# A change to a kernel

A Trainium2 kernel in raw Bass. Each change is traced through the code before it is run; then its result is given, and at the end why.

## The inputs

From the reference program:

~~~python
D_MODEL = 1024
BATCH = 1
SEQ = 2048
DEPTH = 1
DEC_BATCH = 8
DEC_SEQ = 8
PAST_LEN = 16384
PAGE_SIZE = 128
PLE_DIM = 256
MIX_WIDTH = D_MODEL
POOL_WIDTH = MIX_WIDTH // 2
POOL_WINDOWS = (2, 4, 8, 16)
POOL_GROUPS = len(POOL_WINDOWS)
POOL_GROUP_DIM = POOL_WIDTH // POOL_GROUPS
POOL_BUF = max(POOL_WINDOWS) - 1
GLA_VDIM = MIX_WIDTH - POOL_WIDTH
GLA_HEADS = 4
GLA_HEAD_V = GLA_VDIM // GLA_HEADS
GLA_KDIM = GLA_VDIM // 2
GLA_HEAD_K = GLA_KDIM // GLA_HEADS
GLA_GATE_RANK = 16
GLA_GATE_NORMALIZER = 16.0
GLA_CHUNK = 64
D_FF = 2816
CONV_W = 3
CONV_BUF = CONV_W - 1
EPS = 1e-6
SPLIT_IDX = (
    POOL_WIDTH,
    POOL_WIDTH + GLA_KDIM,
    POOL_WIDTH + 2 * GLA_KDIM,
    POOL_WIDTH + 2 * GLA_KDIM + GLA_VDIM,
    POOL_WIDTH + 2 * GLA_KDIM + GLA_VDIM + GLA_GATE_RANK,
)
IN_PROJ_DIM = SPLIT_IDX[-1] + GLA_VDIM
kernel_name = "pool_gla_hybrid_decode_step"
_drawn_inputs = setup_inputs
def setup_inputs(seed: int = 0) -> dict:
    key = jax.random.key(seed)
    ks = list(jax.random.split(key, 32))
    ctr = [0]
    def nrm(shape, scale):
        kk = ks[ctr[0]]
        ctr[0] += 1
        return jax.random.normal(kk, shape, jnp.float32) * scale
    def gain(shape):
        return 1.0 + nrm(shape, 0.02)
    Ld = (DEPTH,)
    return {
        "x_prompt": nrm((BATCH, SEQ, D_MODEL), 1.0),
        "x_sample": nrm((DEC_BATCH, DEC_SEQ, D_MODEL), 1.0),
        "state_pool": nrm(Ld + (DEC_BATCH, POOL_BUF, POOL_WIDTH), 1.0),
        "state_gla": nrm(Ld + (DEC_BATCH, GLA_HEADS, GLA_HEAD_K, GLA_HEAD_V), 1.0),
        "state_conv": nrm(Ld + (DEC_BATCH, CONV_BUF, D_FF), 1.0),
        "p_prompt": nrm(Ld + (BATCH, SEQ, PLE_DIM), 1.0),
        "p_sample": nrm(Ld + (DEC_BATCH, DEC_SEQ, PLE_DIM), 1.0),
        "g_pre_mix": gain(Ld + (D_MODEL,)),
        "w_in": nrm(Ld + (D_MODEL, IN_PROJ_DIM), D_MODEL ** -0.5),
        "w_gk2": nrm(Ld + (GLA_GATE_RANK, GLA_KDIM), GLA_GATE_RANK ** -0.5),
        "b_gk2": nrm(Ld + (GLA_KDIM,), 0.02),
        "w_pool": nrm(Ld + (POOL_GROUPS, POOL_GROUP_DIM, POOL_GROUP_DIM), POOL_GROUP_DIM ** -0.5),
        "pool_scale": gain(Ld + (POOL_WIDTH,)),
        "gla_norm": gain(Ld + (GLA_HEAD_V,)),
        "w_o": nrm(Ld + (MIX_WIDTH, D_MODEL), MIX_WIDTH ** -0.5),
        "g_post_mix": gain(Ld + (D_MODEL,)),
        "g_pre_ffn": gain(Ld + (D_MODEL,)),
        "w_up": nrm(Ld + (D_MODEL, 2 * D_FF), D_MODEL ** -0.5),
        "w_conv": nrm(Ld + (CONV_W, D_FF), CONV_W ** -0.5),
        "b_conv": nrm(Ld + (D_FF,), 0.02),
        "w_down": nrm(Ld + (D_FF, D_MODEL), D_FF ** -0.5),
        "g_post_ffn": gain(Ld + (D_MODEL,)),
        "w_ple": nrm(Ld + (PLE_DIM, D_MODEL), PLE_DIM ** -0.5),
        "w_ple_gate": nrm(Ld + (D_MODEL, D_MODEL), D_MODEL ** -0.5),
    }
def setup_inputs(seed=0):
    import zlib
    import numpy as np
    out = dict(_drawn_inputs(seed))
    spreads = {}
    factors = {'b_gk2': 6.265,
     'pool_scale': 4.401,
     'gla_norm': 6.177,
     'g_post_mix': 3.602,
     'g_pre_ffn': 2.809,
     'b_conv': 5.246,
     'g_post_ffn': 4.94}
    for name, (base, spread) in spreads.items():
        noise = np.random.default_rng([zlib.crc32(name.encode()), seed]).standard_normal(out[name].shape)
        drawn = base * np.exp(spread * noise) if base else spread * noise
        out[name] = __import__('jax').numpy.asarray(drawn.astype(out[name].dtype))
    for name, factor in factors.items():
        out[name] = (out[name] * factor).astype(out[name].dtype)
    return out
~~~

## The kernel

This version passes the check below. Parts that the changes do not touch are left out, as marked.

~~~python
from contextlib import ExitStack
import itertools
import concourse.bass as bass
from concourse import mybir
F32 = mybir.dt.float32
F32R = mybir.dt.float32r
U8 = mybir.dt.uint8
ALU = mybir.AluOpType
ACT = mybir.ActivationFunctionType
P = 128
D = 1024
KD = D // P
# ... lines 13 to 16 left out
HEADS, KDIM, VDIM = 4, 64, 128
# ... lines 18 to 25 left out
TILES = ((0, 256, NS), (256, 384, 0), (640, 384, 0), (1024, 384, 0), (1408, 384, 0), (1792, 256, 0))
NT = len(TILES)
LAST = NT - 1
TM = 384
CM = TM // P
ZM = 16 + 256 + 24 * NSEQ
GM = 2 + TM
W_IN_UNITS = ([768, 896] + [512, 640] + [None] * 4 + [P * j for j in range(4)] + [1552 + P * j for j in range(4)])
V_COL = 1024
GLOW_COL = 1536
DOWN_PARTS = ((0, 8), (8, 7), (15, 7))
# ... lines 37 to 42 stand in the diff
BUILT = 9 + 3 + 3 + 4 * len(LEVELS) + 3 + (1 + 1) + 5 + (1 + 3) + (1 + 7) + (1 + 15)
C_GAINS, C_TAPS, C_BCONV, C_SCALE, C_BGK, C_GHEAD = 0, 32, 104, 128, 136, 144
C_GK, C_GLOW, C_POOL, C_ALL = 152, 408, 664, 1176
def chunks(t):
    return TILES[t][1] // P
def pieces(t):
    return chunks(t) + (TILES[t][2] > 0)
def plan():
    units, outs, ticks = [], [], []
    def ple(t, s):
        units.append((t, "ple", s))
# ... lines 54 to 94 left out
    t, kind, m = unit
    return t == LAST and (kind == "in" and m % 2 == 1 or kind == "gate" and m >= 3)
UNITS, OUTS, TICKS = plan()
KEPT_NO = {unit[1:]: j for j, unit in enumerate(unit for unit in UNITS if unit[0] == 0 and unit[1] in ("in", "gate", "o"))}
KEEP_LO = [unit[0] == 0 and unit[1:] in KEPT_NO for unit in UNITS]
FOLDED = [unit[0] == 0 and unit[1] == "o" for unit in UNITS]
LOADS_BOTH = [unit[0] > 0 and unit[1] == "o" for unit in UNITS]
NATIVE = [unit[0] == LAST and unit[1] == "gate" and unit[2] < 2 for unit in UNITS]
LOADS_LO = [unit[0] > 0 and unit[1:] in KEPT_NO and not made_again(unit) and not native
            for unit, native in zip(UNITS, NATIVE)]
HIS_MADE = list(itertools.accumulate(not native and not both for native, both in zip(NATIVE, LOADS_BOTH)))
LOS_MADE = list(itertools.accumulate(not loaded and not native for loaded, native in zip(LOADS_LO, NATIVE)))
UNIT_NO = {name: n for n, name in enumerate(UNITS)}
OUT_NO = {name: n for n, name in enumerate(OUTS)}
TICK_NO = {name: n for n, name in enumerate(TICKS)}
class Signal:
    def __init__(self, sem, counts, step=1):
        self.sem, self.step, self.seen = sem, step, 0
        self.first = [sum(counts[:t]) for t in range(len(counts) + 1)]
    def did(self, instruction, t, j=0):
        assert self.seen == self.first[t] + j, (self.seen, self.first, t, j)
        self.seen += 1
        instruction.then_inc(self.sem, self.step)
    def did_two(self, instruction, t, j):
        assert self.seen == self.first[t] + j, (self.seen, self.first, t, j)
        self.seen += 2
        instruction.then_inc(self.sem, 2 * self.step)
    def at(self, t, j=0):
        assert t >= 0
        return self.sem, (self.first[t] + j + 1) * self.step
# ... lines 125 to 127 left out
    def did(self, instruction):
        self.n += 1
        instruction.then_inc(self.sem, 1)
    def now(self):
        return self.sem, self.n
def hybrid_layer(nc, x_feat, p_feat, z_feat, g_feat, state_gla, packed,
# ... lines 134 to 136 left out
    with ctx:
# ... lines 138 to 144 left out
        def at(name, shape, offset, dtype=F32):
            return nc.alloc_sbuf_tensor_at(name, shape, dtype, offset=offset)
# ... lines 147 to 196 left out
        h_hi = own("h_hi", [P, KD, TM], F32R)
        h_at = region(KD * TM)
        h_lo = at("h_lo", [P, KD, TM], h_at, F32R)
# ... lines 200 to 210 left out
        outT = mixer.put("outT", [P, HEADS, TM])
        ogT = mixer.put("ogT", [P, HEADS, TM])
# ... lines 213 to 217 left out
        out_sq = at("out_sq", [P, HEADS, TM], A_at)
        v_at = mixer.next
        v_tok = mixer.put("v_tok", [P, CM, HEADS * P])
        kd_at = mixer.next
        kd_tok = mixer.put("kd_tok", [P, CM, 2, P])
        after = Space(opnd_at, 2 * 2 * TM + 2 * 2 * CM * 64)
# ... lines 224 to 259 left out
        sq = at("sq", [P, 2, TM], sq_at)
# ... lines 261 to 264 left out
        total = own("total", [P, TM])
# ... lines 266 to 275 left out
        def signal(name, counts=1, step=1):
            return Signal(sem(name), [counts] * NT if isinstance(counts, int) else counts, step)
# ... lines 278 to 284 left out
        x_loaded, p_loaded = signal("x_loaded", [0] + [1] * LAST, 16), signal("p_loaded", 1, 16)
        states_loaded, s_loaded = sem("states_loaded"), sem("s_loaded")
        y_stored = signal("y_stored", 3, 16)
        others_stored = sem("others_stored")
        x_squared, x_added = signal("x_squared", KD), signal("x_added", KD - 1)
        x_summed, x_rooted, h_made = signal("x_summed"), signal("x_rooted"), signal("h_made", KD)
        h_hi_made, h_lo_made = signal("h_hi_made", KD), signal("h_lo_made", KD)
        glow_made, glow_copied, gk_made = signal("glow_made"), signal("glow_copied"), signal("gk_made")
        gk_abs_read, gk_logged, gk_min_made = signal("gk_abs_read"), signal("gk_logged"), signal("gk_min_made")
        cum_made = signal("cum_made", 2)
        qk_made, diag_made, diag_taken = signal("qk_made"), signal("diag_made"), signal("diag_taken")
        gap_made, decayed, operands = signal("gap_made", 7), signal("decayed", 7), signal("operands", 7)
        scored, taken = signal("scored", 7), signal("taken", 7)
        opnd_cleared = signal("opnd_cleared", 4)
        kd_gap_made, kd_decayed, cum_decayed = signal("kd_gap_made"), signal("kd_decayed"), signal("cum_decayed")
        kd_made, qb_made, kd_turned, kd_copied = signal("kd_made"), signal("qb_made"), signal("kd_turned"), signal("kd_copied")
        state_summed, state_made = signal("state_summed", per_chunk), signal("state_made", per_chunk)
        chunk_out, chunk_copied = signal("chunk_out", per_chunk), signal("chunk_copied", per_chunk)
        small_begun = sem("small_begun")
        small_out, small_copied, masked_kd = sem("small_out"), sem("small_copied"), sem("masked_kd")
# ... lines 305 to 311 stand in the diff
        windows_made, z_saved = signal("windows_made", POOLG), signal("z_saved")
        u_made = signal("u_made", POOLG)
        o_squared, o_added, o_summed, o_rooted = signal("o_squared", KD), signal("o_added", KD - 1), signal("o_summed"), signal("o_rooted")
        mixed_made, x_mixed = signal("mixed_made", KD), signal("x_mixed", KD)
        f_hi_made, f_lo_made = signal("f_hi_made", KD), signal("f_lo_made", KD)
        f_squared, f_added, f_summed, f_rooted = signal("f_squared", KD), signal("f_added", [0] + [KD - 1] * LAST), signal("f_summed", [0] + [1] * LAST), signal("f_rooted")
        first_f_taken = sem("first_f_taken")
        past_put, past_saved = signal("past_put", NF), signal("past_saved", NF)
        tap2_made, tap1_made, tap0_made = signal("tap2_made", NF), signal("tap1_made", NF), signal("tap0_made", NF)
        gelu_made, gelu_scaled = signal("gelu_made", NF), signal("gelu_scaled", NF)
        y_hi_made, y_lo_made = signal("y_hi_made", NF), signal("y_lo_made", NF)
        d_squared, d_added, d_summed, d_rooted = signal("d_squared", KD), signal("d_added", KD - 1), signal("d_summed"), signal("d_rooted")
        ffn_made = signal("ffn_made", KD)
        x_done = signal("x_done", KD)
        xg_hi_made, xg_lo_made = signal("xg_hi_made", KD), signal("xg_lo_made", KD)
        p_hi_made, p_lo_made = signal("p_hi_made"), signal("p_lo_made")
        gated, y_added = signal("gated", KD), signal("y_added", KD)
        def width(t):
            return TILES[t][1] + TILES[t][2]
# ... lines 331 to 348 left out
            return ap[begin:begin + P * parts * width(t)].rearrange("(p k c) -> p k c", p=P, k=parts)
        def state_no(t, c):
            return (sum(per_chunk[:t]) + c) % 4
        def out_bank(name):
            n = OUT_NO[name]
            return n % GBANKS, n // GBANKS
        def evacuated(name):
            bank, before = out_bank(name)
            return emptied[bank], before + 1
        def level_whole(ap, h, t):
# ... lines 359 to 365 stand in the diff
            return ple_end[:, :] if m == KD - 1 else ple[:, m % 4, :]
        def landing(n):
            return landed[n % SLOTS], 16 * sum(1 + LOADS_LO[k] for k in range(n % SLOTS, n + 1, SLOTS))
        def keeping(n):
            return kept[n % SLOTS], 16 * sum(KEEP_LO[k] + FOLDED[k] for k in range(n % SLOTS, n + 1, SLOTS))
        def tick(name):
            return ticks, TICK_NO[name] + 1
        def end_tick(unit):
            t, kind, m = unit
            if (kind, m) == ("in", 7):
# ... lines 376 to 381 left out
        def _(sp):
# ... lines 383 to 390 left out
            def keep_los(n):
                for k in range(keep_next[0], n + 1):
                    if FOLDED[k]:
                        sp.wait_ge(hi_made, HIS_MADE[k])
                        sp.dma_start(kept_hi[UNITS[k][2]], exact(w_hi[k % SLOTS][:, :, :])).then_inc(kept[k % SLOTS], 16)
                    if KEEP_LO[k]:
                        sp.wait_ge(lo_made, LOS_MADE[k])
                        sp.dma_start(kept_lo[KEPT_NO[UNITS[k][1:]]], exact(w_lo[k % SLOTS][:, :, :])).then_inc(
                            kept[k % SLOTS], 16)
                keep_next[0] = n + 1
            def load_unit(n):
                unit = UNITS[n]
                if n >= SLOTS:
                    keep_los(n - SLOTS + 1)
                    sp.wait_ge(*end_tick(UNITS[n - SLOTS]))
# ... lines 406 to 446 left out
            for n in range(SLOTS, len(UNITS)):
                t, kind, m = UNITS[n]
# ... lines 449 to 491 left out
        def _(pool):
# ... lines 493 to 522 left out
            for h in range(HEADS):
# ... lines 524 to 535 left out
            for t in range(NT):
# ... lines 537 to 552 left out
                for g, w in enumerate(WINDOWS):
                    pool.wait_ge(*evacuated((t, "in", 8 + g)))
# ... lines 555 to 557 left out
                    while h < w:
# ... lines 559 to 561 left out
                            left, k = left + 1, 2 * k
                        dst = win[g] if left % 2 else win_spare
                        pool.wait_ge(*adds.now())
                        last = pool.tensor_tensor(dst[:, 2 * h - 1:zw], src[:, 2 * h - 1:zw], src[:, h - 1:zw - h], ALU.add)
                        if 2 * h < w:
                            adds.did(last)
                        src, h = dst, 2 * h
                    windows_made.did(last, t, g)
                if small(t):
                    tail = Z[:, :, 16 + np_:].rearrange("p g (s t) -> p s t g", t=24)
                    for s in range(NSEQ):
# ... lines 573 to 578 stand in the diff
                        pool.wait_ge(*tap0_made.at(t, f - 2))
                        pool.wait_ge(*past_saved.at(t, f - 2))
                    else:
                        pool.wait_ge(*f_lo_made.at(t, KD - 1))
                        if t:
                            pool.wait_ge(*past_saved.at(t - 1, NF - 1))
                    last = pool.tensor_copy(x[:, 0:2], g_past[:, :, f])
                    if small(t):
                        xs = x[:, 2 + np_:2 + np_ + 10 * NSEQ].rearrange("p (s t) -> p s t", t=10)
                        last = pool.tensor_copy(xs[:, :, 0:2], g_state[:, :, :, f])
                    past_put.did(last, t, f)
                    pool.wait_ge(*past_put.at(t, f))
                    pool.wait_ge(*evacuated((t, "up", 2 * f)))
# ... lines 592 to 596 left out
        def _(act):
            logs = Chain(sem("logs"))
            hi_next = [0]
            def make_hi(n):
                for k in range(hi_next[0], min(n + 1, len(UNITS))):
                    one_hi(k)
                hi_next[0] = max(hi_next[0], n + 1)
            def one_hi(n):
                if n < len(UNITS) and FOLDED[n]:
# ... lines 606 to 608 left out
                    act.wait_ge(folds_made, UNITS[n][2] + 1)
                    act.activation(w_hi[s][:, 0:POOLG, :].rearrange("p k c -> p (k c)"), X[fold_bank(n)][:, :],
                                   ACT.Copy).then_inc(hi_made, 1)
                elif n < len(UNITS) and not NATIVE[n] and not LOADS_BOTH[n]:
                    s, parts = n % SLOTS, parts_of(UNITS[n])
# ... lines 614 to 643 left out
            def h_split(t, m):
                act.wait_ge(*h_made.at(t, m))
                h = h_full if t else h_first
                h_hi_made.did(act.activation(h_hi[:, m, 0:width(t)], h[:, m, 0:width(t)], ACT.Copy), t, m)
# ... lines 648 to 662 left out
            def evacuate_in(t, m):
# ... lines 664 to 675 left out
                elif m >= 12:
                    last = act.activation(ogT[:, m - 12, 0:w], G[b][:, 0:w], ACT.Silu)
                elif m >= 2:
# ... lines 679 to 706 left out
            def copy_out(t, c):
                first = 0 if c % 2 else 3
                act.wait_ge(*chunk_out.at(t, c))
                for b in range(2):
                    last = act.activation(outT[:, b:HEADS:2, cols(c)],
                                          X[first + b][:, 0:2 * P].rearrange("p (d c) -> p d c", c=P), ACT.Copy)
                chunk_copied.did(last, t, c)
            def copy_small_out(t):
                act.wait_ge(small_out, 1)
                for b in range(2):
                    last = act.activation(outT[:, b:HEADS:2, prompt(t):width(t)],
                                          X[3 + b][:, 0:2 * NS].rearrange("p (d c) -> p d c", c=NS), ACT.Copy)
                last.then_inc(small_copied, 1)
            def square_out(t):
                act.wait_ge(*chunk_copied.at(t, chunks(t) - 1))
                last = act.activation(out_sq[:, :, 0:prompt(t)], outT[:, :, 0:prompt(t)], ACT.Square)
                if not small(t):
                    out_squared.did(last, t)
            def square_small_out(t):
                act.wait_ge(small_copied, 1)
                out_squared.did(act.activation(out_sq[:, :, prompt(t):width(t)], outT[:, :, prompt(t):width(t)], ACT.Square), t)
            def pool_split(t, g):
                act.wait_ge(*u_made.at(t, g))
                act.wait_ge(*tick((t, "in", 15)))
                last = act.activation(h_hi[:, g, 0:prompt(t)], win[g][:, 16:16 + prompt(t)], ACT.Copy)
                if small(t):
                    last = act.activation(h_hi[:, g, prompt(t):width(t)].rearrange("p (s t) -> p s t", t=SLEN),
                                          of_samples(win[g], t)[:, :, 16:24], ACT.Copy)
                pool_hi_made.did(last, t, g)
            def root_heads(t):
# ... lines 737 to 743 stand in the diff
                act.wait_ge(*tick((t, "o", m)))
                square(G[b], sq, total, t, m, o_squared, o_added)
                act.activation(mixed[:, m, 0:width(t)], G[b][:, 0:width(t)], ACT.Copy).then_inc(emptied[b], 1)
            def root_o(t):
                act.wait_ge(*o_summed.at(t))
                o_rooted.did(root(rms, X[4], t), t)
            def f_split(t, m):
                w = width(t)
                act.wait_ge(*x_mixed.at(t, m))
                f_hi_made.did(act.activation(h_hi[:, m, 0:w], xr[t % 2][:, m, 0:w], ACT.Copy, scale=gains[:, 2, m:m + 1]), t, m)
            def f_square(t, m):
                square(xr[t % 2][:, m, :], sq, total, t, m, f_squared, f_added)
# ... lines 756 to 758 left out
            def conv_gelu(t, f):
                x, c, np_, w = gx[f % 2], cg[f % 2], prompt(t), width(t)
                tap, bias = taps[:, 2, f:f + 1], bias_conv[:, f:f + 1]
                act.wait_ge(*evacuated((t, "up", 2 * f)))
                act.wait_ge(*past_put.at(t, f))
                if f >= 2:
                    act.wait_ge(*evacuated((t, "up", 2 * f - 3)))
# ... lines 766 to 775 left out
            def y_split(t, f):
                act.wait_ge(*evacuated((t, "up", 2 * f + 1)))
# ... lines 778 to 781 left out
            def evacuate_down(t, m):
# ... lines 783 to 787 left out
                square(G[b], sq, total, t, m, d_squared, d_added)
# ... lines 789 to 795 left out
            def p_split(t):
                act.wait_ge(*p_loaded.at(t))
                act.wait_ge(*evacuated((t, "up", 2 * NF - 1)))
# ... lines 799 to 811 left out
            def finish(n):
                t, kind, m = UNITS[n]
                if kind == "in":
                    evacuate_in(t, m)
                elif kind == "o":
                    evacuate_o(t, m)
                elif kind == "gate":
                    evacuate_gate(t, m)
                elif kind == "down" and m % 3 == 2:
# ... lines 821 to 833 left out
            for n, (t, kind, m) in enumerate(UNITS):
# ... lines 835 to 882 left out
                if (kind, m) == ("gate", 1) and t < LAST:
                    for h in range(HEADS):
# ... lines 885 to 888 left out
                if (kind, m, t) == ("o", 0, 0):
# ... lines 890 to 894 left out
                    for h in range(HEADS):
# ... lines 896 to 908 left out
                if kind == "up":
                    f = m // 2
                    if m == 0:
                        if t == 0:
                            root_o(t)
                            make_hi(n + 3)
                            for k in range(KD):
                                f_split(t, k)
                                first_square(xr[0][:, k, :], sq, total, k, f_squared, first_f_taken)
# ... lines 918 to 922 left out
                    elif m:
                        y_split(t, f - 1)
                if kind == "down":
# ... lines 926 to 940 left out
                    elif m == 2:
# ... lines 942 to 954 left out
            finish(len(UNITS) - 1)
        @block.vector
        def _(dve):
# ... lines 958 to 962 left out
            def make_lo(n):
                for k in range(lo_next[0], min(n + 1, len(UNITS))):
                    one_lo(k)
                lo_next[0] = max(lo_next[0], n + 1)
            def one_lo(n):
                if n < len(UNITS) and FOLDED[n]:
# ... lines 969 to 975 left out
                elif n < len(UNITS) and not LOADS_LO[n] and not NATIVE[n]:
                    s, parts = n % SLOTS, parts_of(UNITS[n])
# ... lines 978 to 980 left out
            def add_square(t, m, start, ring, squared, added):
# ... lines 982 to 985 left out
                added.did(dve.tensor_tensor(start[:, 0:w], start[:, 0:w], ring[:, m % 2, 0:w], ALU.add), t, m - 1)
            def add_x(t, m):
                add_square(t, m, total_x, sq_x, x_squared, x_added)
            def add_o(t, m):
                add_square(t, m, total, sq, o_squared, o_added)
            def add_d(t, m):
                add_square(t, m, total, sq, d_squared, d_added)
            def norm_x(t, m):
# ... lines 994 to 997 left out
                h_made.did(dve.scalar_tensor_tensor(h[:, m, 0:w], xr[t % 2][:, m, 0:w], gains[:, 0, m:m + 1],
                                                    rms_x[:, 0:w], ALU.mult, ALU.mult), t, m)
            def h_rest(t, m):
# ... lines 1001 to 1006 left out
                h_lo_made.did(dve.tensor_tensor(h_lo[:, m, 0:w], h[:, m, 0:w], exact(h_hi[:, m, 0:w]),
                                                ALU.subtract), t, m)
            def least_gate(t):
# ... lines 1010 to 1012 left out
                for d in range(2):
                    last = dve.tensor_scalar(gk_min[:, d, 0:w], X[d][:, 0:w], bias_gk[:, d:d + 1], 0.0, ALU.add, ALU.min)
                gk_min_made.did(last, t)
            def sum_gate(t):
# ... lines 1017 to 1020 left out
                for d in range(2):
                    going = keep_small if small(t) else keep
                    cum_made.did(dve.tensor_tensor_scan(cum[:, d, 0:w], going[:, 0:w], gk_min[:, d, 0:w], 0.0,
                                                        ALU.mult, ALU.add), t, d)
# ... lines 1025 to 1031 left out
            def make_operand(t, n):
# ... lines 1033 to 1039 left out
                dve.tensor_tensor(level_view(opnd[n % 4], h, t, 0), level_view(kT, h, t, 0),
                                  level_view(gap[n % 2], h, t, 0), ALU.mult)
                out = queries[n % 4][:, :, 0:w // 2].rearrange("p d (n h) -> p d n h", h=h)
                operands.did(dve.tensor_tensor(out, level_view(qT, h, t, 1), level_view(gap[n % 2], h, t, 1), ALU.mult), t, n)
            def make_qk(t):
                w = width(t)
                for m in range(4):
                    dve.wait_ge(*evacuated((t, "in", m)))
                qk_made.did(dve.tensor_tensor(qk[:, :, 0:w], qT[:, :, 0:w], kT[:, :, 0:w], ALU.mult), t)
            def take_diag(t):
# ... lines 1050 to 1052 left out
                for b in range(2):
                    diag = sums[:, b, 0:nc_].unsqueeze(2).broadcast_to([P, nc_, P])
                    eye = ident[:, :].rearrange("p (o c) -> p o c", o=1).broadcast_to([P, nc_, P])
                    last = dve.tensor_tensor(A[:, b, 0:nc_, :], eye, diag, ALU.mult)
                    if small(t):
                        diag = sums[0:NS, b, nc_:nc_ + 2].unsqueeze(2).broadcast_to([NS, 2, NS])
                        eye = ident[0:NS, 0:NS].rearrange("p (o c) -> p o c", o=1).broadcast_to([NS, 2, NS])
                        last = dve.tensor_tensor(A_s[:, b, :, :], eye, diag, ALU.mult)
# ... lines 1061 to 1088 left out
            def decayed_kq(t):
                w = width(t)
                dve.wait_ge(*kd_decayed.at(t))
                kd_made.did(dve.tensor_tensor(gap[1][:, :, 0:w], gap[1][:, :, 0:w], kT[:, :, 0:w], ALU.mult), t)
                dve.wait_ge(*cum_decayed.at(t))
                qb_made.did(dve.tensor_tensor(qT[:, :, 0:w], qT[:, :, 0:w], cum[:, :, 0:w], ALU.mult), t)
            def next_state(t, c):
# ... lines 1096 to 1099 left out
                elif t:
                    dve.wait_ge(*state_made.at(t - 1, chunks(t - 1) - 1))
                col = P * c + P - 1
                for d in range(2):
                    for b in range(2):
                        r = head_rows(b)
                        last = dve.scalar_tensor_tensor(new[r, d, :], old[r, d, :], cum[r, d, col:col + 1],
                                                        X[c][r, 256 * d + P * b:256 * d + P * b + P], ALU.mult, ALU.add)
                state_made.did(last, t, c)
            def mask_kd():
                dve.wait_ge(*kd_copied.at(0))
                kd = kd_tok[0:NS, 2, :, :].rearrange("p d (o k) -> p o (d k)", o=1)
                for s in range(NSEQ):
                    last = dve.tensor_scalar(kd_m[:, s, :], kd_tok[0:NS, 2, :, :].rearrange("p d k -> p (d k)"),
                                             of_seq[:, s:s + 1], None, ALU.mult)
                last.then_inc(masked_kd, 1)
            def next_small_state(k):
# ... lines 1117 to 1120 left out
                for d in range(2):
                    for b in range(2):
                        r = head_rows(b)
                        last = dve.scalar_tensor_tensor(S_s[r, s, d, :], S_s[r, s, d, :], cum[r, d, col:col + 1],
                                                        X[k % 4][r, 256 * d + P * b:256 * d + P * b + P],
                                                        ALU.mult, ALU.add)
                last.then_inc(small_state, 1)
            def make_u(t, g):
# ... lines 1129 to 1132 left out
                if t == 0:
                    chain(dve.tensor_tensor(x[:, 16:32], x[:, 16:32], edge[:, g, :], ALU.mult))
                    dve.tensor_tensor(x[:, 16:32], x[:, 16:32], z[:, 16:32], ALU.subtract)
                    first = 32
                last = dve.scalar_tensor_tensor(x[:, first:16 + np_], x[:, first:16 + np_], 1.0 / w, z[:, first:16 + np_],
                                                ALU.mult, ALU.subtract)
                if small(t):
                    xs = of_samples(x, t)[:, :, 16:24]
                    last = dve.scalar_tensor_tensor(xs, xs, 1.0 / w, of_samples(z, t)[:, :, 16:24], ALU.mult, ALU.subtract)
                u_made.did(last, t, g)
            def scale_pool_rows():
                dve.wait_ge(tables_loaded, 16)
                dve.tensor_tensor(w_pool, w_pool, scale_pool.unsqueeze(2).broadcast_to([P, POOLG, P]),
                                  ALU.mult).then_inc(pool_scaled, 1)
            def pool_rest(t, g):
                np_, w = prompt(t), width(t)
                dve.wait_ge(*pool_hi_made.at(t, g))
                dve.wait_ge(*u_made.at(t, g))
                last = dve.tensor_tensor(h_lo[:, g, 0:np_], win[g][:, 16:16 + np_], exact(h_hi[:, g, 0:np_]), ALU.subtract)
                if small(t):
                    last = dve.tensor_tensor(h_lo[:, g, np_:w].rearrange("p (s t) -> p s t", t=SLEN),
# ... lines 1154 to 1172 stand in the diff
                w = width(t)
                x = mixed[:, m, 0:w]
                dve.wait_ge(*o_rooted.at(t))
                mixed_made.did(dve.scalar_tensor_tensor(x, x, gains[:, 1, m:m + 1], rms[:, 0:w], ALU.mult, ALU.mult), t, m)
            def add_mixed(t, m):
                w = width(t)
                x = xr[t % 2][:, m, 0:w]
                dve.wait_ge(*mixed_made.at(t, m))
                x_mixed.did(dve.tensor_tensor(x, x, mixed[:, m, 0:w], ALU.add), t, m)
            def f_rest(t, m):
                w = width(t)
                dve.wait_ge(*f_hi_made.at(t, m))
                dve.wait_ge(*x_mixed.at(t, m))
                f_lo_made.did(dve.scalar_tensor_tensor(h_lo[:, m, 0:w], xr[t % 2][:, m, 0:w], gains[:, 2, m:m + 1],
                                                       exact(h_hi[:, m, 0:w]), ALU.mult, ALU.subtract), t, m)
            def add_f(t, m):
                add_square(t, m, total, sq, f_squared, f_added)
            def norm_step(t, s):
                if s < KD:
                    norm_mixed(t, s)
# ... lines 1193 to 1199 stand in the diff
                b, _n = out_bank((t, "up", 2 * f))
                dve.wait_ge(*tick((t, "up", 2 * f)))
                if f == 0:
                    dve.wait_ge(*f_rooted.at(t))
                else:
                    if f >= 2:
                        dve.wait_ge(*tap2_made.at(t, f - 2))
                        dve.wait_ge(*past_saved.at(t, f - 2))
                last = dve.tensor_tensor(x[:, 2:2 + np_], G[b][:, 0:np_], rms_up[:, 0:np_], ALU.mult)
                if small(t):
                    xs = x[:, 2 + np_:2 + np_ + 10 * NSEQ].rearrange("p (s t) -> p s t", t=10)
                    last = dve.tensor_tensor(xs[:, :, 2:10], G[b][:, np_:w].rearrange("p (s t) -> p s t", t=SLEN),
                                             rms_up[:, np_:w].rearrange("p (s t) -> p s t", t=SLEN), ALU.mult)
                last.then_inc(emptied[b], 1)
            def add_taps(t, f):
                x, c, np_, w = gx[f % 2], cg[f % 2], prompt(t), width(t)
                for k in (1, 0):
                    dve.wait_ge(*(tap2_made if k else tap1_made).at(t, f))
                    tap = taps[:, k, f:f + 1]
                    last = dve.scalar_tensor_tensor(c[:, 0:np_], x[:, k:k + np_], tap, c[:, 0:np_], ALU.mult, ALU.add)
                    if small(t):
                        xs = x[:, 2 + np_:2 + np_ + 10 * NSEQ].rearrange("p (s t) -> p s t", t=10)[:, :, k:k + SLEN]
                        cs = c[:, np_:w].rearrange("p (s t) -> p s t", t=SLEN)
                        last = dve.scalar_tensor_tensor(cs, xs, tap, cs, ALU.mult, ALU.add)
                    (tap1_made if k else tap0_made).did(last, t, f)
            def gate_up(t, f):
# ... lines 1226 to 1228 left out
                gelu_scaled.did(dve.tensor_tensor(c[:, 0:w], c[:, 0:w], rms_up[:, 0:w], ALU.mult), t, f)
                dve.wait_ge(*gelu_scaled.at(t, f))
                dve.wait_ge(*tick((t, "up", 2 * f + 1)))
                dve.tensor_tensor(yf[f % 2][:, 0:w], c[:, 0:w], G[b][:, 0:w], ALU.mult).then_inc(emptied[b], 1)
            def y_rest(t, f):
                w = width(t)
                dve.wait_ge(*y_hi_made.at(t, f))
                dve.wait_ge(*evacuated((t, "up", 2 * f + 1)))
                y_lo_made.did(dve.tensor_tensor(y_lo[:, f, 0:w], yf[f % 2][:, 0:w], exact(y_hi[:, f, 0:w]),
                                                ALU.subtract), t, f)
            def norm_ffn(t, m):
# ... lines 1240 to 1242 left out
                ffn_made.did(dve.scalar_tensor_tensor(x, x, gains[:, 3, m:m + 1], rms[:, 0:w], ALU.mult, ALU.mult), t, m)
            def add_ffn(t, m):
                x = xr[t % 2][:, m, 0:width(t)]
                dve.wait_ge(*ffn_made.at(t, m))
                x_done.did(dve.tensor_tensor(x, x, ffn_out[:, m, 0:width(t)], ALU.add), t, m)
            def add_two_ffn(t, m):
                x, two = xr[t % 2][:, m:m + 2, 0:width(t)], slice(m, m + 2)
                dve.wait_ge(*ffn_made.at(t, m + 1))
                x_done.did_two(dve.tensor_tensor(x, x, ffn_out[:, two, 0:width(t)], ALU.add), t, m)
# ... lines 1252 to 1267 left out
            def gate(t, m):
                w = width(t)
                x = sig[:, m % 2, 0:w]
                dve.wait_ge(*evacuated((t, "gate", m)))
                gated.did(dve.tensor_tensor(x, x, ple_block(t, m)[:, 0:w], ALU.mult), t, m)
# ... lines 1273 to 1275 left out
                y_added.did(dve.tensor_tensor(y_out[:, m, 0:w], x, xr[t % 2][:, m, 0:w], ALU.add), t, m)
# ... lines 1277 to 1286 left out
            for n, (t, kind, m) in enumerate(UNITS):
                make_lo(n + 1)
                if kind == "in":
# ... lines 1290 to 1315 left out
                        decayed_kq(t)
                    if m == 13:
                        if small(t):
                            mask_kd()
                        for c in range(chunks(t)):
                            next_state(t, c)
                    if m in (14, 15):
                        make_u(t, 2 * m - 28)
                        make_u(t, 2 * m - 27)
                    if m in (12, 14, 15) and t:
                        for k in {12: (0, 1, 2, 3), 14: (4, 5), 15: (6, 7)}[m]:
# ... lines 1327 to 1339 stand in the diff
                    pool_rest(t + 1, 2)
                    pool_rest(t + 1, 3)
                if kind == "o":
                    if m == 0 and t:
                        gate(t - 1, EARLY_GATES - 1)
                    if m >= 2:
                        add_o(t, m - 1)
                    if t == 0 and 1 <= m <= 4:
                        next_small_state(m - 1)
                if (kind, m) == ("ple", 1) and t < LAST:
# ... lines 1350 to 1358 left out
                if kind == "up":
# ... lines 1360 to 1380 left out
                    elif m:
                        gate_up(t, f - 1)
                if kind == "down":
# ... lines 1384 to 1404 left out
                    elif m == 2:
# ... lines 1406 to 1424 left out
        def _(pe):
# ... lines 1426 to 1508 left out
            def sum_state(t, c):
                take(c, state_made.at(t, c))
                pe.wait_ge(*kd_copied.at(t))
                pe.wait_ge(*evacuated((t, "v", c)))
# ... lines 1513 to 1517 left out
            def out_chunk(t, c):
# ... lines 1519 to 1521 left out
                pe.wait_ge(*evacuated((t, "v", c)))
# ... lines 1523 to 1540 left out
            def out_small(d):
                np_ = prompt(0)
                if d == 0:
                    for b in range(2):
                        take(3 + b, (small_copied, 1))
                    pe.wait_ge(*evacuated((0, "v", chunks(0))))
# ... lines 1547 to 1573 left out
            def fold(n):
                s = n % SLOTS
                take(fold_bank(n), (lo_made, LOS_MADE[n]))
                pe.wait_ge(pool_scaled, 1)
                pe.wait_ge(*landing(n))
                for g in range(POOLG):
                    last = pe.matmul(X[fold_bank(n)][:, cols(g)], w_pool[:, g, :], stage[s][:, g, :], start=True, stop=True)
                last.then_inc(folds_made, 1)
            def sum_heads(t):
                take(HEADS_SUM_BANK, heads_rooted.at(t))
                pe.wait_ge(*out_squared.at(t))
                for h in range(HEADS):
# ... lines 1586 to 1588 left out
            def spread_heads(t):
# ... lines 1590 to 1592 left out
                for h, x in enumerate(HEAD_BANKS[t > 0]):
                    take(x, head_scaled.at(t, h))
# ... lines 1595 to 1597 left out
            def sum_o(t):
                take(4, o_rooted.at(t))
                pe.wait_ge(*o_added.at(t, KD - 2))
                o_summed.did(ones_sum(X[4], total, t), t)
# ... lines 1602 to 1607 left out
            def first_f_block(k):
                if k == 0:
                    take(4, f_rooted.at(0))
                first_sum(X[4], sq, total, k, f_squared, first_f_taken)
            def sum_f(t):
                take(3, f_rooted.at(t))
                pe.wait_ge(*f_added.at(t, KD - 2))
                f_summed.did(ones_sum(X[3], total, t), t)
            def sum_d(t):
                take(4, d_rooted.at(t))
                pe.wait_ge(*d_added.at(t, KD - 2))
                d_summed.did(ones_sum(X[4], total, t), t)
            def halves_ready(n):
                if NATIVE[n]:
                    pe.wait_ge(*landing(n))
                elif LOADS_BOTH[n]:
                    pe.wait_ge(*landing(n))
                elif LOADS_LO[n]:
                    pe.wait_ge(hi_made, HIS_MADE[n])
                else:
                    pe.wait_ge(lo_made, LOS_MADE[n])
            def whole_unit(n, hi, lo, ready=None):
                t, kind, m = UNITS[n]
                s = n % SLOTS
# ... lines 1632 to 1638 stand in the diff
                    last = product(ps, t, w_hi[s][:, k, :], w_lo[s][:, k, :], hi[:, k, :], lo[:, k, :], k == 0, k == KD - 1)
                    if k == KD - 1:
                        last.then_inc(ticks, 1)
            def mix_lo_made(t, k):
                return pool_lo_made.at(t, k) if k < POOLG else head_lo_made.at(t, k - POOLG)
            def keep_warm(ps, count):
                for _ in range(count):
                    pe.matmul(ps[:, 0:P], ones[:, :], ones[:, :], start=True, stop=True)
            def units_by_block(first, count, hi, lo, ready, lag=0, meanwhile=None, warm=0):
                t = UNITS[first][0]
                banks = [G[out_bank(UNITS[n])[0]] for n in range(first, first + count)]
                open_bank(UNITS[first])
                keep_warm(banks[0], warm)
                for step in range(KD + lag):
# ... lines 1653 to 1659 stand in the diff
                        if k == 0:
                            open_bank(UNITS[first + n])
                            halves_ready(first + n)
                        if 0 <= k < KD:
                            last = product(ps, t, w_hi[s][:, k, :], w_lo[s][:, k, :], hi[:, k, :], lo[:, k, :],
                                           k == 0, k == KD - 1)
                            if k == KD - 1:
                                last.then_inc(ticks, 1)
            def values(n, banks):
                t, kind, m = UNITS[n]
# ... lines 1670 to 1672 left out
                for c in range(pieces(t)):
# ... lines 1674 to 1677 left out
                    for k in (2 * m - 8, 2 * m - 7):
                        pe.matmul(ps, h_hi[:, k, some], hi[:, k % 2, :], start=k == 0, stop=False)
                        pe.matmul(ps, h_lo[:, k, some], hi[:, k % 2, :], start=False, stop=False)
                        last = pe.matmul(ps, h_hi[:, k, some], lo[:, k % 2, :], start=False, stop=k == KD - 1)
# ... lines 1682 to 1685 left out
            def native_by_block(first, count, operand, ready):
                t = UNITS[first][0]
                for k in range(KD):
                    pe.wait_ge(*ready.at(t, k))
                    for n in range(first, first + count):
                        if k == 0:
                            open_bank(UNITS[n])
                            halves_ready(n)
                        ps = G[out_bank(UNITS[n])[0]][:, 0:width(t)]
# ... lines 1695 to 1698 left out
            def ple_out(n, q):
                t, kind, half = UNITS[n]
# ... lines 1701 to 1709 left out
            def down_part(n):
                t, kind, m = UNITS[n]
                s = n % SLOTS
                first, parts = DOWN_PARTS[m % 3]
                halves_ready(n)
                name = (t, "down", m // 3)
                ps = G[out_bank(name)[0]] if m % 3 else open_bank(name)
                for k in range(parts):
                    if m < 3:
                        pe.wait_ge(*y_lo_made.at(t, first + k))
                    last = product(ps, t, w_hi[s][:, k, :], w_lo[s][:, k, :], y_hi[:, first + k, :], y_lo[:, first + k, :],
                                   first + k == 0, first + k == NF - 1)
                last.then_inc(ticks, 1)
            pe.wait_ge(built, 1)
# ... lines 1724 to 1730 stand in the diff
            v_banks = {}
            for n, (t, kind, m) in enumerate(UNITS):
                if kind == "in" and FOLDED[n + 2]:
                    fold(n + 2)
                if kind == "in":
                    if 4 <= m < 8:
                        values(n, v_banks)
                    elif t or m >= 2:
                        whole_unit(n, h_hi, h_lo, None if m else h_lo_made.at)
                    if m == 0 and t:
# ... lines 1741 to 1743 left out
                    for level in {5: (0, 1), 7: (2, 3), 9: (4, 5), 10: (6,)}.get(m, ()):
                        scores(t, level)
                    if m == 11:
                        turn_kd(t)
                    if m == 12:
                        for c in range(chunks(t)):
                            sum_state(t, c)
                    if 13 <= m < 13 + chunks(t):
                        out_chunk(t, m - 13)
                    if m in (14, 15) and small(t):
# ... lines 1754 to 1759 stand in the diff
                        ple_out(n, q)
                        if m and q == 1 and t < LAST:
                            sum_o(t + 1)
                    if m == 0 and t < LAST:
                        sum_heads(t + 1)
                    if m == 0 and t == LAST:
                        sum_d(t)
                elif kind == "gate":
                    if t == LAST and m < 2:
                        if m == 0:
                            native_by_block(n, 2, xr[t % 2], x_done)
                    else:
                        whole_unit(n, xg_hi, xg_lo, xg_lo_made.at if m == (0 if t < LAST else 2) else None)
# ... lines 1773 to 1779 stand in the diff
                    if m == 0 and t == 0:
# ... lines 1781 to 1787 stand in the diff
                        sum_f(t)
                else:
                    down_part(n)
                    if t < LAST:
                        if m == 9:
                            sum_x(t + 1)
                        if m == 12:
                            make_glow(t + 1)
                        if m == 13:
                            make_gk(t + 1)
_INS = ["x_feat", "p_feat", "z_feat", "g_feat", "state_gla", "packed",
        "w_in_units", "w_o_units", "w_up_units", "w_down_units", "w_ple_units", "w_gate_units"]
_OUTS = [(D * (SEQ + NS),), (P, POOLG, 16), (1, 1, HEADS, KDIM, VDIM), (P, 2, NF),
         (P, NSEQ * HIST * POOLG), (1, NSEQ, HEADS, KDIM, VDIM), (P, NSEQ, 2, NF)]
def kernel(**inputs):
# ... lines 1803 to 1805 left out
    def units(w, cols, width=P):
# ... lines 1807 to 1830 left out
    v_units = _np.asarray(inputs["w_in"])[0, :, V_COL:V_COL + HEADS * VDIM].reshape(4, 2, P, -1)
# ... lines 1832 to 1871 left out
~~~

## The check

Each version is built for the chip and then run in the instruction-level simulator with its race detector on. The run must end, and the outputs must be finite and agree with the reference within bounds. A version can fail by a data race, a semaphore race, a deadlock, NaN or inf, wrong values, a read of memory that it has not written, or a refusal by the build. The simulator fills memory that was never written with NaN and refuses most reads of bytes that still belong to an earlier tile.

## Change 1, to the kernel above

~~~diff
--- before.py
+++ after.py
@@ -37,6 +37,7 @@
 SLOTS = 4
 GBANKS = 3
 EARLY_GATES = 3
+F_ADDS_ON_POOL = 1
 SMALL = (0, 4, 1, 5, 2, 6, 3, 7)
 HEAD_BANKS, HEADS_SUM_BANK = ((4, 3, 0, 1), (4, 1, 2, 0)), 3
 Y_PIECES = (((0, 3), (3, 6), (6, 8)), ((0, 4), (4, 7), (7, 8)))
@@ -305,7 +306,7 @@
         small_summed, small_state, small_stored = sem("small_summed"), sem("small_state"), sem("small_stored")
         out_squared, heads_summed, heads_rooted = signal("out_squared"), signal("heads_summed"), signal("heads_rooted")
         heads_spread = signal("heads_spread")
-        head_scaled, head_gated = signal("head_scaled", HEADS), signal("head_gated", HEADS)
+        head_scaled, heads_gated = signal("head_scaled", HEADS), signal("heads_gated")
         pool_scaled, folds_made = sem("pool_scaled"), sem("folds_made")
         pool_hi_made, pool_lo_made = signal("pool_hi_made", POOLG), signal("pool_lo_made", POOLG)
         head_hi_made, head_lo_made = signal("head_hi_made", HEADS), signal("head_lo_made", HEADS)
@@ -359,7 +360,7 @@
             w = width(t) if h <= 4 else prompt(t)
             return ap[:, :, 0:w].rearrange("p d (n w) -> p d n w", w=2 * h)
         def fold_bank(n):
-            return 2 if UNITS[n][2] < 2 else 4
+            return 2 if UNITS[n][2] < 3 else 4
         def ple_block(t, m):
             if t == LAST:
                 return ple_last[:, m, :]
@@ -573,6 +574,13 @@
                         last = pool.tensor_copy(z_state[:, 60 * s:60 * s + 60].rearrange("p (t g) -> p t g", g=POOLG),
                                                 tail[:, s, 24 - HIST:, :])
                 z_saved.did(pool.tensor_copy(z_past[:, :, 1:16], Z[:, :, 16 + np_ - HIST:16 + np_]), t)
+                if t == F_ADDS_ON_POOL:
+                    for m in range(1, KD):
+                        pool.wait_ge(*f_squared.at(t, m))
+                        if m > 1:
+                            pool.wait_ge(*f_added.at(t, m - 2))
+                        f_added.did(pool.tensor_tensor(total[:, 0:width(t)], total[:, 0:width(t)], sq[:, m % 2, 0:width(t)],
+                                                       ALU.add), t, m - 1)
                 for f in range(NF):
                     x = gx[f % 2]
                     if f >= 2:
@@ -737,7 +745,7 @@
                 act.wait_ge(*heads_summed.at(t))
                 heads_rooted.did(root(rms_heads, X[HEADS_SUM_BANK], t, VDIM), t)
             def head_split(t, h):
-                act.wait_ge(*head_gated.at(t, h))
+                act.wait_ge(*head_scaled.at(t, h))
                 head_hi_made.did(act.activation(h_hi[:, 4 + h, 0:width(t)], outT[:, h, 0:width(t)], ACT.Copy), t, h)
             def evacuate_o(t, m):
                 b, _n = out_bank((t, "o", m))
@@ -1154,19 +1162,23 @@
                                              of_samples(win[g], t)[:, :, 16:24],
                                              exact(h_hi[:, g, np_:w]).rearrange("p (s t) -> p s t", t=SLEN), ALU.subtract)
                 pool_lo_made.did(last, t, g)
-            def gate_head(t, h):
+            def gate_heads(t):
+                w = width(t)
+                dve.wait_ge(*out_squared.at(t))
+                for h in range(HEADS):
+                    dve.wait_ge(*evacuated((t, "in", 12 + h)))
+                heads_gated.did(dve.tensor_tensor(outT[:, :, 0:w], outT[:, :, 0:w], ogT[:, :, 0:w], ALU.mult), t)
+            def scale_head(t, h):
                 w = width(t)
                 x = outT[:, h, 0:w]
                 dve.wait_ge(*heads_spread.at(t))
+                dve.wait_ge(*heads_gated.at(t))
                 head_scaled.did(dve.scalar_tensor_tensor(x, x, gain_head[:, 0:1], X[HEAD_BANKS[t > 0][h]][:, 0:w],
                                                          ALU.mult, ALU.mult), t, h)
+            def head_rest(t, h):
+                w = width(t)
+                dve.wait_ge(*head_hi_made.at(t, h))
                 dve.wait_ge(*head_scaled.at(t, h))
-                dve.wait_ge(*evacuated((t, "in", 12 + h)))
-                head_gated.did(dve.tensor_tensor(x, x, ogT[:, h, 0:w], ALU.mult), t, h)
-            def head_rest(t, h):
-                w = width(t)
-                dve.wait_ge(*head_hi_made.at(t, h))
-                dve.wait_ge(*head_gated.at(t, h))
                 head_lo_made.did(dve.tensor_tensor(h_lo[:, 4 + h, 0:w], outT[:, h, 0:w], exact(h_hi[:, 4 + h, 0:w]),
                                                    ALU.subtract), t, h)
             def norm_mixed(t, m):
@@ -1193,7 +1205,7 @@
                     add_mixed(t, s)
                 if s >= 2:
                     f_rest(t, s - 2)
-                if s >= 3 and t:
+                if s >= 3 and t and t != F_ADDS_ON_POOL:
                     add_f(t, s - 2)
             def gate_scale(t, f):
                 x, np_, w = gx[f % 2], prompt(t), width(t)
@@ -1327,13 +1339,14 @@
                             x_rest(t - 1, k)
                 if (kind, m) == ("gate", 0) and t < LAST or (kind, m, t) == ("o", 0, 0):
                     u = t + 1 if kind == "gate" else 0
+                    gate_heads(u)
                     for g in range(POOLG if t == 0 and kind == "o" else 2):
                         pool_rest(u, g)
                 if (kind, m) == ("gate", 1) and t < LAST or (kind, m, t) == ("o", 0, 0):
                     u = t + 1 if kind == "gate" else 0
-                    gate_head(u, 0)
+                    scale_head(u, 0)
                     for h in range(1, HEADS):
-                        gate_head(u, h)
+                        scale_head(u, h)
                         head_rest(u, h - 1)
                     head_rest(u, HEADS - 1)
                 if (kind, m) == ("gate", 2) and t < LAST:
@@ -1632,7 +1645,7 @@
                 halves_ready(n)
                 ps = open_bank((t, kind, m))
                 for k in range(KD):
-                    if k == 2 and kind == "o" and FOLDED[n + 2]:
+                    if kind == "o" and FOLDED[n + 2] and k == (KD - 1 if m == 2 else 2):
                         fold(n + 2)
                     if ready:
                         pe.wait_ge(*ready(t, k))
@@ -1653,7 +1666,7 @@
                     if 1 <= step <= KD and meanwhile:
                         meanwhile(step - 1)
                     if step < KD:
-                        pe.wait_ge(*ready.at(t, step))
+                        pe.wait_ge(*ready(t, step))
                     for n, ps in enumerate(banks):
                         s = (first + n) % SLOTS
                         k = step - lag if n == count - 1 else step
@@ -1724,7 +1737,7 @@
             keep_warm(G[0], 28)
             pe.wait_ge(built, 3)
             sum_x(0)
-            units_by_block(0, 2, h_hi, h_lo, h_lo_made, 2, warm=20)
+            units_by_block(0, 2, h_hi, h_lo, h_lo_made.at, 2, warm=20)
             pe.wait_ge(tables_loaded, 16)
             make_glow(0)
             make_gk(0)
@@ -1754,6 +1767,7 @@
                         out_small(m - 14)
                     if m == 15 and t == 0:
                         sum_heads(t)
+                        fold(n + 3)
                         spread_heads(t)
                 elif kind == "ple":
                     for q in range(4):
@@ -1773,7 +1787,10 @@
                     if t < LAST and m == 0:
                         spread_heads(t + 1)
                 elif kind == "o":
-                    whole_unit(n, h_hi, h_lo, None if m else mix_lo_made)
+                    if t == 0 and m == 0:
+                        units_by_block(n, 2, h_hi, h_lo, mix_lo_made, 0, lambda k: fold(n + 3) if k == 5 else None)
+                    elif t or m > 1:
+                        whole_unit(n, h_hi, h_lo, None if m else mix_lo_made)
                     if t == 0 and m in (0, 2):
                         sum_small_states(m // 2)
                 elif kind == "up":
@@ -1781,7 +1798,7 @@
                         sum_small_states(2)
                         sum_o(t)
                         sum_small_states(3)
-                        units_by_block(n, 3, h_hi, h_lo, f_lo_made, 5, first_f_block, warm=10)
+                        units_by_block(n, 3, h_hi, h_lo, f_lo_made.at, 5, first_f_block, warm=10)
                     elif t or m > 2:
                         whole_unit(n, h_hi, h_lo, None if m else f_lo_made.at)
                     if m == 0 and t:
~~~

### Trace

1. Hunks in order.
- Constant `F_ADDS_ON_POOL = 1`.
- `head_gated` (HEADS counts) becomes `heads_gated` (one per tile).
- `fold_bank`: o2 moves from X[4] to X[2].
- Pool adds the seven f squares of tile 1, touching `total`, `sq` and `f_added`.
- ACT `head_split` waits on `head_scaled`.
- DVE gets `gate_heads` (all of outT times ogT), then `scale_head`; `head_rest` waits on `head_scaled`.
- `norm_step` skips `add_f` for tile 1.
- The DVE loop places `gate_heads` at gate 0, or at o 0 of tile 0.
- `whole_unit` folds at k = 7 for m = 2.
- `units_by_block` takes `ready` as a function; two callers now pass `.at`.
- PE calls `fold(n + 3)` at in 15, runs o0 and o1 as a block with a fold inside, and skips o1.

2. Builder asserts on `f_added`. Its counts are [0, 7, 7, 7, 7, 7], so first[1] = 0 and first[2] = 7. The Pool body stands before the vector body. Pool does j = 0..6 with `seen` 0..6, leaving 7. DVE's first `did` is then t = 2, j = 0, which needs 7. The assert holds, and only tile 1 would work this way. The semaphore's total is unchanged.

3. Ordering of the Pool adds. At m = 1 Pool waits `f_squared.at(1, 1)` = 8 + 1 + 1 = 10, so both squares, total's start and sq[1], are written; ScalarE's queue is strict FIFO. At m = 2 it waits for 11 and `f_added` >= 1. At m = 7 it waits for 16 and `f_added` >= 6. The Trainium skill's GPSIMD page says consecutive Pool instructions are no barrier between Q7 cores; here the wait on the previous add's own increment stands between them. Operands are fp32 SBUF, 384 wide inside [P, TM] and [P, 2, TM], legal on Pool.

4. Who else touches `total` and `sq` afterwards? PE's `sum_f(1)` waits `f_added.at(1, 6)` = 7, then `f_summed`, then ACT's f root. The d squares come later on ACT, and DVE's d adds wait on those. Before them, f squares need `x_mixed`, hence `o_rooted`, hence `sum_o` and DVE's last o add. Both ends close. DVE's first `f_added` increment, in tile 2, follows Pool's seventh through that chain, so no wait can be met by the wrong engine.

5. Can Pool stall the others there? It has finished windows and `z_saved` of tile 1. It needs `f_squared(1, 0..7)`, which needs `x_mixed` from DVE's `norm_step` and earlier `f_added` counts from Pool itself. What it delays is `past_put(1, 0)`, read by ACT's `conv_gelu(1, 0)`. That also waits on `evacuated` for up 0, which `gate_scale` gives only after `f_rooted(1)`. So the squares precede it in any case. No cycle.

6. Does DVE lose an ordering by dropping `add_f(1, m)`? Its later writes to xr[1] in `add_ffn` follow `gate_scale`, which waits on `f_rooted(1)`, after all ACT reads of xr. Closed.

7. Head values. Old: out * gain * rms, then * ogT. New: out * ogT, then * gain * rms. `out_sq` must hold ungated squares: `gate_heads` waits `out_squared.at(t)`. For tile 0 that count is raised only by `square_small_out`, after `square_out` on the same FIFO engine, so every read of outT is done, and the copies into outT before them. ogT is covered by `evacuated` of in 12..15. The product is right up to rounding.

8. Head handshakes. `scale_head` waits `heads_gated` and `heads_spread`. ACT splits after `head_scaled(t, h)`, the final value now. `head_rest` waits on both. PE's `take(x, head_scaled.at(t, h))` still names the last PSUM reader. Does a later write to ogT lose its guard? ACT's wait on `head_scaled` implies `heads_gated`, since `scale_head` waited on it. Closed.

9. Could `gate_heads(t + 1)` at gate 0 wait for something later? PE's `sum_heads(t + 1)` at ple 0, before gate 0, already needs `out_squared`; `evacuated` in 15 belongs to a unit before that. `scale_head` sits at gate 1 and `spread_heads` is issued at gate 0. For tile 0, PE issues `sum_heads(0)` at in 15. No cycle is shown.

10. Folds of tile 0. in 14 folds o0, in 15 folds o1 and, at its end, o2 through n + 3. The o0/o1 block folds o3 at step 6 (meanwhile(5)). o2 folds o4 at k = 7, o3 folds o5, o4 folds o6, o5 folds o7. Each occurs once and in order, so `folds_made` = m + 1 stays true. PE and readers both use `fold_bank`: o0, o1, o2 in X[2], the rest in X[4].

11. Does `fold(o2)` before `spread_heads(0)` deadlock? `take(2)` waits for lo of o1. DVE makes it in `make_lo(n + 1)` at the top of o0, ahead of `gate_heads` and `scale_head`. It needs ACT's hi of o1. In the passing code DVE's old gate_head also stood behind lo(o1), and ACT's head split waited on it, so hi(o1) stands before the head splits on ACT. The root of heads needs only `heads_summed`, issued before the fold. No need for the spread appears.

12. Landing. o2 reuses the slot of in 14, o3 that of in 15. `load_unit(o3)` needs `end_tick(in 15)` and `keep_los(o0)`, that is hi and lo of o0; neither depends on the block. `load_unit(o4)` needs the tick of o0 and keeps of o1, both met before o2's k = 7. SP's remaining loop lines are left out, so other waits there cannot be tested.

13. The block: lag 0, steps 0..7. `ready(t, step)` is `mix_lo_made`, a function; the other two callers pass bound `.at`. `native_by_block` keeps its own `ready.at` with `x_done`. o0 and o1 use two of three G banks; o1's previous tenant is in 14, emptied by ACT without the heads. `halves_ready(o1)` needs lo(o1), as in step 11. Step 4 needs head 0: PE has issued the spread. At step 6, X[4] waits for head 0's scale, which comes earlier. Ticks end as o0 then o1, in TICK order. Each bank keeps its own start and stop.

14. hi(o3) on ACT: could it stand before the head splits and now block? The old fold of o3 was inside o1, after o0's head blocks, so it cannot stand there. lo(o3) is made at DVE's o2 top, after `next_small_state(0)`, whose sum PE issues right after the block. PE's o2 fold at k = 7 therefore waits on work already issued.

15. Small states. `sum_small_states(0)` moves behind o1 but DVE waits for it only in o m = 1, after making lo(o2). X[2] is next reused through `take`, which carries lo of o2. Closed.

16. Weighing: no fault is found. The riskiest new access is Pool's update of `total` in tile 1, closed by `sum_f` waiting `f_added.at(t, KD - 2)` and the counts of step 2. Next is the earlier `fold(o2)`, closed by `make_lo(n + 1)` at o0. The remaining doubt is the SP lines left out. The forecast is a pass.

Verdict before the run: it passes the check (chance of passing: 86 in 100).

### Result

The version passed the check. It also gave the right result on a Trainium2 chip.

## Why change 1 passed

A near version deadlocked:

~~~text
DeadlockException: Deadlock detected!
simulate(): machine quiescent with 19 timeline(s) still parked — deadlock:
  core 0 I-13369: parked on SemWait { wait: SyncWait { sync_type: semaphore, id: 112, ant_name: Some("lo_made"), wait_mode: sem_ge_imm, wait_value: Some(19), wait_reg: None }, receive_overhead_ns: 12 }
  core 0 I-1930: parked on SemWait { wait: SyncWait { sync_type: semaphore, id: 190, ant_name: Some("f_lo_made"), wait_mode: sem_ge_imm, wait_value: Some(8), wait_reg: None }, receive_overhead_ns: 35 }
[cut]
~~~

From that version to this one:

~~~diff
--- before.py
+++ after.py
@@ -361,5 +361,5 @@
             return ap[:, :, 0:w].rearrange("p d (n w) -> p d n w", w=2 * h)
         def fold_bank(n):
-            return 2 if UNITS[n][2] < 2 else 4
+            return 2 if UNITS[n][2] < 3 else 4
         def ple_block(t, m):
             if t == LAST:
~~~

The riskiest spot is `fold(n + 3)` placed before `spread_heads(t)` at in 15 of tile 0. That fold is of o2. It runs `take(fold_bank(n), (lo_made, LOS_MADE[n]))`, so the bank's next user waits until DVE has made o2's low half. Tile 0 has 16 "in" units, then o0, o1 and o2, and none of them loads its low half, so that count is 19.

DVE makes o2's low half in `make_lo(n + 1)` at the top of o1. That comes after the `scale_head` calls in o0, which wait on `heads_spread`. The spread for tile 0 takes X[4], X[3], X[0] and X[1], from `HEAD_BANKS`. With `return 2 if UNITS[n][2] < 3 else 4` o2 folds into X[2], outside that list. For its bank the fold waits only for o1's low half, made at the top of o0 before the heads; its other waits, `pool_scaled` and `landing(n)`, are the same in both versions.

The near version's `< 2` put o2 in X[4]. The spread then waited for `lo_made` 19, and DVE waited for the spread. The message prints exactly `lo_made` with 19, likely PE's wait in `spread_heads`. The wait on `f_lo_made` 8 is downstream, likely Pool's before its first `past_put`. The rule comes from the code: a bank taken before the spread must not be one the spread needs if its release comes after the spread. The body of `take` is left out, but its use and the message agree.

The trace in hindsight. The forecast was right. Step 11 decided it: "`take(2)` waits for lo of o1", made at the top of o0. That shows the early fold can start, but the step looked only at what the fold waits for. It did not ask whether the release the fold leaves behind, `lo_made` 19, falls on a bank of `spread_heads(0)`. Step 10 had X[2] for o2, and step 13 used X[4] for head 0, but the two were not joined; step 15 follows X[2] only to the small states.

Steps 9 and 12 rest partly on the left-out plan and SP lines, and step 11's place of hi(o1) on ACT on left-out ACT lines. The result settles those doubts for deadlock, and the Pool adds on `total` in tile 1.

To carry over. When a PE operation that takes a PSUM bank is moved ahead of others, check both the release it waits for and the release it leaves: no operation between it and that release's producer may need the same bank if the producer waits for that operation.
